# A change to a kernel

A Trainium2 kernel in raw Bass. Each change is traced through the code before it is run; then its result is given, and at the end why.

## The inputs

From the reference program:

~~~python
D_MODEL = 1024
BATCH = 1
SEQ = 512
DEPTH = 2
D_PLE = 256
D_LRU = 3 * D_MODEL // 4
D_RET = 3 * D_MODEL // 4
D_SGU = D_MODEL // 2
D_MIX = D_LRU + D_RET + D_SGU
LRU_BLOCKS = 8
LRU_BLOCK_DIM = D_LRU // LRU_BLOCKS
CONV_WIDTH = 4
LRU_C = 8.0
RET_HEADS = 6
RET_HEAD_DIM = D_RET // RET_HEADS
RET_CHUNK = 128
ROPE_BASE = 10000.0
SGU_GROUPS = 4
SGU_GROUP_DIM = D_SGU // SGU_GROUPS
SGU_CHUNK = 128
D_IN = 2 * D_LRU + 4 * D_RET + 3 * D_SGU
EPS = 1e-6
_first_inputs = first_inputs
_narrow_inputs = first_inputs
DEPTH_2 = 1
GRID_W = 64
CTX_LEN = 256
HEAD_DIM = 128
N_Q_HEADS = 4
N_KV_HEADS = 2
Q_PER_KV = N_Q_HEADS // N_KV_HEADS
ATTN_WIDTH = N_Q_HEADS * HEAD_DIM
KV_WIDTH = N_KV_HEADS * HEAD_DIM
AXIS_DIM = HEAD_DIM // 2
ROPE_THETA = 10000.0
Q_BLOCK = 128
CONV_WIDTH_2 = D_MODEL - ATTN_WIDTH
CONV_K = 3
MIX_WIDTH = ATTN_WIDTH + CONV_WIDTH_2
Q_END = ATTN_WIDTH
K_END = Q_END + KV_WIDTH
KV_END = K_END + KV_WIDTH
CB_END = KV_END + CONV_WIDTH_2
N_EXPERTS = 32
def setup_inputs(seed=0):
    out = dict(first_inputs(seed))
    for name, value in second_inputs(seed + 1).items():
        if name != "x":
            out[name + "_2"] = value
    return out
def setup_inputs(seed=0):
    import zlib
    import numpy as np
    out = dict(_drawn_inputs(seed))
    spreads = {}
    factors = {'lru_b_a': 4.919,
     'lru_b_x': 2.79,
     'g_norm2_2': 3.917,
     'g_q_2': 2.812,
     'b_router_2': 4.48,
     'b_gate_up_2': 6.141,
     'b_down_2': 22.208}
    for name, (base, spread) in spreads.items():
        noise = np.random.default_rng([zlib.crc32(name.encode()), seed]).standard_normal(out[name].shape)
        drawn = base * np.exp(spread * noise) if base else spread * noise
        out[name] = __import__('jax').numpy.asarray(drawn.astype(out[name].dtype))
    for name, factor in factors.items():
        out[name] = (out[name] * factor).astype(out[name].dtype)
    return out
~~~

## The kernel

This version passes the check below. Parts that the changes do not touch are left out, as marked.

~~~python
from contextlib import ExitStack
import numpy as np
import concourse.bass as bass
from concourse import mybir
F32 = mybir.dt.float32
F32R = mybir.dt.float32r
I32 = mybir.dt.int32
U32 = mybir.dt.uint32
ALU = mybir.AluOpType
ACT = mybir.ActivationFunctionType
AX = mybir.AxisListType
N_CONST = 6
# ... lines 13 to 15 left out
P = 128
S = 512
D = 1024
DK = D // P
ST = S // P
L = 2
LRU_T = 768 // P
LRU_BLOCK = 96
HEADS = 6
CONV = 4
SGU_G = 4
CTX = 256
QH, KVH = 4, 2
KEYS = S + CTX
KT = KEYS // P
E_N, TOP = 32, 4
DFF = 1024
LIMIT, ALPHA = 7.0, 1.702
BLOCKS = 48
LISTS = BLOCKS + 2
ACC_ROWS = S + P
UNIT = 4096
HALF = UNIT // 2
HALVES = 12
RAW, SPLIT = 6, 4
# ... lines 41 to 46 stand in the diff
    v, a, n = "V", "A", iter(range(1, 100))
    col = lambda pool, *names: [(g, True, pool, g) for g in names]
    def partial(name, count, last):
        return [(f"{name}.{q}", True, "part", next(n)) if q < count - 1 else (f"{name}.{q}", True, a, last)
                for q in range(count)]
    out = col(a, "xl0", "xl1", "xl2") + col(v, "gl0") + col(a, "xl3", "xl4", "xl5") + \
        col(v, *(f"gl{i}" for i in range(1, 6)))
    for g, count in ((0, 4), (1, 2)):
        out += [(f"lru{g}.{w}", False, a, f"i{3 * g + 2}") for w in range(2)]
        out += partial(f"v{g}", count, f"v{g}.{ST - 1}")
        out += col(v, *(f"gr{i}" for i in (range(2) if g == 0 else range(2, 6))))
    for h in range(HEADS):
        out += col(v, f"q{h}", f"k{h}")
    out += partial("vs", 4, f"vs{ST - 1}")
    out += col(v, *(f"gs{i}" for i in range(4)), *(f"u{i}" for i in range(4)))
    out += partial("wo", 16, f"w{DK - 1}")
    out += col(a, *(f"g{i}" for i in range(DK)))
    out += [(f"ple{i}", False, v, f"p{DK - 1}") for i in range(4)]
    return out, next(n) - 1
def tail_pieces():
# ... lines 67 to 136 left out
def build(nc, io):
    ctx = ExitStack()
    with ctx:
        def sb(name, shape, dt=F32):
            return ctx.enter_context(nc.sbuf_tensor(name, shape, dt))
        def sem(name):
            return ctx.enter_context(nc.semaphore(name))
        hT = sb("hT", [P, DK, S])
        ident = sb("ident", [P, P])
        ones = sb("ones", [P, P])
        before = sb("before", [P, P])
        cst = sb("cst", [P, C_END])
        brt = sb("router_bias", [P, E_N])
        cond = sb("cond", [P, DK, 2])
        tri = sb("tri", [P, P])
        par_all = sb("par_all", [P, L, NPAR])
        par = sb("par", [P, NPAR])
        par2 = sb("par2", [P, NPAR2])
        mv = sb("mv", [P, ST, 2])
        bn = sb("bn", [P, ST, 6])
        small = sb("small", [P, 64])
        ada = sb("ada", [P, 48, 2])
        coef = sb("coef", [P, 3, DK])
        list_tok = sb("slot_tokens", [P, LISTS], I32)
        list_gate = sb("slot_gates", [P, LISTS])
        lst = sb("lst", [P, 2, 2], I32)
        rows_i = sb("rows_i", [P, 2], I32)
        np_i = sb("np_i", [1, 1], I32)
        be_r = sb("be_r", [1, LISTS], I32)
        scr_size = 17700
        early = ExitStack()
        mix = early.enter_context(nc.sbuf_tensor("mix", [P, 16, S], F32))
        pieces = early.enter_context(nc.sbuf_tensor("pieces", [P, A_RAW, PIECE], F32))
        wps = early.enter_context(nc.sbuf_tensor("pieces_split", [P, A_SPLIT, 2, PIECE], F32R))
        ys = early.enter_context(nc.sbuf_tensor("y_split", [P, 2, DK, S], F32R))
        scr = early.enter_context(nc.sbuf_tensor("scr", [P, scr_size], F32))
        early.close()
        early = ExitStack()
        early.enter_context(nc.sbuf_tensor("tiles_0_3", [P, 4, S], F32))
        hcs = early.enter_context(nc.sbuf_tensor("context_split", [P, 2, DK, CTX], F32R))
# ... lines 177 to 183 stand in the diff
        h_sb = sb("hidden", [P, D])
        act_buf = sb("act_buf", [P, 3, S])
        b_split = sb("bias_split", [P, 3 * D], F32R)
        sel = sb("expert_rows", [P, 2, P], F32R)
        be_bc = sb("block_experts", [P, LISTS])
        xg, y_sb = xgy[:, 0:2, :], xgy[:, 2:4, :]
        b_raw = xgy[0:2 * E_N, 0:3, :].rearrange("p a b -> p (a b)")
        place = h_sb[:].rearrange("p (s k q) -> p s k q", s=2, k=TOP)
        flat = act_buf[:].rearrange("p a b -> p (a b)")
        owner = flat[:, 0:2 * TOP * 3 * LISTS].rearrange("p (s k c b) -> p s k c b", s=2, k=TOP, c=3)
        reached = flat[:, 2 * TOP * 3 * LISTS:2 * TOP * 3 * LISTS + TOP * (LISTS + 1)].rearrange("p (k b) -> p k b", k=TOP)
        at_ = 2 * TOP * 3 * LISTS + TOP * (LISTS + 1)
        first_past, rem = flat[:, at_:at_ + TOP], flat[:, at_ + TOP:at_ + 2 * TOP]
        empty = flat[:, at_ + 2 * TOP:at_ + 2 * TOP + LISTS]
        glu, thb, lin = (act_buf[:, i, :] for i in range(3))
        ps = ctx.enter_context(nc.psum_tensor("ps", [P, 8, 512], F32))
        def carve(at, *dims):
            n = int(np.prod(dims))
            assert at[0] + n <= scr_size, at
            v = scr[:, at[0]:at[0] + n]
            at[0] += n
            if len(dims) == 2:
                v = v.rearrange("p (a b) -> p a b", a=dims[0])
            return v
# ... lines 208 to 254 left out
        h2n = carve(at, ST, D)
        assert at[0] <= 6 * D
        h2_dram = nc.dram_tensor("h2_rows", [S, D], F32, kind="Internal").ap()
        acc_dram = nc.dram_tensor("acc_rows", [ACC_ROWS, D], F32, kind="Internal").ap()
# ... lines 259 to 362 left out
        ATT_SCALE = float(P) ** -0.5
        SH1, SC1, GT1, SH2, SC2, GT2 = range(0, 48, 8)
        def tail_sp(sp):
            for t in range(A_RAW, len(TAIL)):
                sp.wait_ge(*piece_done(L, t - A_RAW, tail=True))
                sp.dma_start(pieces[:, t % A_RAW, :], io["pieces"][L * NP + t]).then_inc(p_in[t % A_RAW], 16)
            bias_sp(sp)
            for t in range(ST):
                sp.wait_ge(h2n_ready, t + 1)
                sp.dma_start(h2_dram[t * P:(t + 1) * P, :], h2n[:, t, :]).then_inc(h2_out, 16)
            experts_sp(sp)
        def tail_pe(pe, mm):
# ... lines 375 to 387 left out
            def features(pool, g, name, rows, cols=S):
# ... lines 389 to 392 left out
                for k in range(DK):
                    for a, b in PRODUCTS:
                        m = mm(out, w[:, a, k, :], rows[:, b, k, :], k == 0 and a + b == 0, k == DK - 1 and a == 1)
                m.then_inc(pool.full, 1)
            def by_token(g, rows, t):
                pe.wait_ge(BA.free, BA.reusable(0, g))
                for k in range(DK):
                    w = wps[:, T_AT[f"v{k // 4}"] % A_SPLIT].rearrange("p c (k n) -> p c k n", k=4)
                    for a, b in PRODUCTS:
                        m = mm(ps[:, BA.bank(g), 0:256], rows[:, b, k, t * P:(t + 1) * P], w[:, a, k % 4, :],
                               k == 0 and a + b == 0, k == DK - 1 and a == 1)
                m.then_inc(BA.full, 1)
            def group(pool, g, pairs, out=None, cols=S):
                pe.wait_ge(pool.free, pool.reusable(0, g))
                out = ps[:, pool.bank(g), 0:cols] if out is None else out
                for j, (a, b) in enumerate(pairs):
                    m = mm(out, a, b, j == 0, j == len(pairs) - 1)
                m.then_inc(pool.full, 1)
            def sums(pool, g, first, n, free_n=True, cols=S):
                pe.wait_ge(pool.free, pool.reusable(0, g))
                for k in range(n):
                    pe.wait_ge(sq2_ready, first + k + 1)
                    m = mm(ps[:, pool.bank(g), 0:cols], ones[:], sq2[:, (first + k) % 2, 0:cols], k == 0, k == n - 1)
# ... lines 416 to 421 left out
            def modulation(j):
                g = f"ar{j}"
                pe.wait_ge(BA.free, BA.reusable(0, g))
                for c in range(4):
                    w = direct(f"ada{j}.{c}")
                    for k in range(DK):
                        m = mm(ps[0:2, BA.bank(g), c * P:(c + 1) * P], cond[:, k, :], w[:, k, :], k == 0, k == DK - 1)
# ... lines 429 to 473 left out
            def scores(n):
# ... lines 475 to 478 left out
                mm(ps[:, b, :], q, kTa[:, h // 2, 0:S], True, True)
                mm(ps[:, b + 1, 0:CTX], q, kTa[:, h // 2, S:KEYS], True, True).then_inc(sc_full, 1)
# ... lines 481 to 492 left out
            for n in range(QH * ST):
# ... lines 494 to 496 left out
                if n % ST == ST - 1:
                    h = n // ST
                    pe.wait_ge(pt_ready, n + 1)
                    for j in range(KT):
                        m = mm(ps[:, 5, :], vall[:, j, (h // 2) * P:(h // 2 + 1) * P], eT[:, j, :], j == 0, j == KT - 1)
# ... lines 502 to 512 left out
            for t in range(ST):
                for k in range(DK):
                    m = mm(ps[:, CV.bank(g), t * E_N:(t + 1) * E_N], h2T[:, k, t * P:(t + 1) * P], w[:, k, :],
# ... lines 516 to 527 left out
            for t in range(ST + 1):
                for t2 in range(min(t + 1, ST)):
                    lhs = before[:] if t2 == t else ones[:]
                    m = mm(ps[:, CV.bank(g), t * E_N:(t + 1) * E_N], lhs, chosen[:, t2, :], t2 == 0, t2 == min(t, ST - 1))
# ... lines 532 to 534 left out
            for t in range(ST):
                pe.wait_ge(onehot_ready, t + 1)
                for k in range(TOP):
                    m = mm(ps[:, CV.bank(g), 0:3 * LISTS], place[:, t % 2, k, :],
                           owner[:, t % 2, k].rearrange("p c b -> p (c b)"), t + k == 0, t + k == ST + TOP - 2)
                m.then_inc(onehot_used if t < ST - 1 else CV.full, 1)
            experts_pe(pe, mm)
        def tail_act(act, squares, root):
            sk = dict(rd=sq2_ready, fr=sq2_free)
            def copy(out, pool, g, cols=S):
                act.wait_ge(pool.full, pool.done(0, g))
                nc.scalar.activation(out, ps[:, pool.bank(g), 0:cols], ACT.Copy).then_inc(pool.free, 1)
# ... lines 547 to 549 left out
            def rows(j):
# ... lines 551 to 553 left out
                nc.scalar.activation(arow[:, j % 2, :], ps[0:2, BA.bank(f"ar{j}"), :], ACT.Copy).then_inc(arow_ready, 1)
                act.drain().then_inc(BA.free, 1)
            ahead_of = Ahead(A_SPLIT)
            def ahead(n):
                for i in ahead_of.up_to(n + A_SPLIT, len(T_SPLIT)):
                    act.wait_ge(*last_use(0, TAIL[T_SPLIT[i - A_SPLIT]]))
                    act.wait_ge(*landed(L, T_SPLIT[i]))
                    nc.scalar.activation(wps[:, i % A_SPLIT, 0], pieces[:, T_SPLIT[i] % A_RAW, :],
                                         ACT.Copy).then_inc(p_high, 1)
            def mixed_high(k):
                nc.scalar.activation(ys[:, 0, k, :], mix[:, 8 + k, :], ACT.Copy).then_inc(mixh, 1)
            root(A, "next", L - 1, 0, D, std2, ready=std2_ready, free=std2_free, per=0)
            act.drain().then_inc(A.free, 1)
            for i in range(1, A_SPLIT):
                act.wait_ge(*landed(L, i))
                nc.scalar.activation(wps[:, i, 0], pieces[:, i % A_RAW, :], ACT.Copy).then_inc(p_high, 1)
# ... lines 570 to 573 left out
            root2(BA, "cnorm", 1, D, cols=CTX)
            squares(DK, DK, lambda k: hT[:, k, :], f_ready, lambda k: k + 1, sq2, free_at=DK - 2, **sk)
            root2(BA, "xnorm", 2, D)
# ... lines 577 to 624 left out
            for n in range(QH * ST):
# ... lines 626 to 630 left out
                nc.scalar.activation(prob[:, n % 2, :], s_, ACT.Exp, bias=small[:, c:c + 1],
                                     scale=ATT_SCALE, accum_out=small[:, c + 3:c + 4]).then_inc(exp_ready, 1)
# ... lines 633 to 642 left out
            root2(CA, "norm2", 11, D)
# ... lines 644 to 654 left out
        def turned_copy(act, n):
# ... lines 656 to 658 left out
            nc.scalar.activation(eT[:, :, t * P:(t + 1) * P], src, ACT.Copy).then_inc(pt_ready, 1)
        def tail_dve(dve, inverse, rope):
# ... lines 661 to 690 left out
            for k in range(DK):
                dve.wait_ge(ch_ready, k + 1)
                nc.vector.scalar_tensor_tensor(hcs[:, 1, k, :], ctxT[:, k, :], ada[:, SH1 + k, 1:2],
                                               hcs[:, 0, k, :].bitcast(F32), ALU.add, ALU.subtract).then_inc(cmm_ready, 1)
            def shifted_low(k):
                dve.wait_ge(y2h_ready, k + 1)
                nc.vector.scalar_tensor_tensor(ys[:, 1, k, :], tmp2[:, k % 4, :], ada[:, SH1 + k, 0:1],
                                               ys[:, 0, k, :].bitcast(F32), ALU.add, ALU.subtract).then_inc(y2_ready, 1)
# ... lines 699 to 783 left out
            for t in range(ST):
                nc.vector.max_index(ix8[:, t, :].bitcast(U32), mx8[:, t, :], logits[:, t, :])
                nc.vector.tensor_scalar(gates[:, t, :], mx8[:, t, 0:TOP], mx8[:, t, 0:1], None, ALU.subtract)
# ... lines 787 to 810 left out
            nc.vector.tensor_tensor(pbase, pend, nblk, ALU.subtract)
# ... lines 812 to 831 left out
            dve.sem_inc(low, 2)
# ... lines 833 to 847 left out
            for t in range(ST):
                slot, own = slotf[:, t * TOP:(t + 1) * TOP], owner[:, t % 2]
                wide = lambda v: v.unsqueeze(2).to_broadcast([P, TOP, LISTS])
                nc.vector.tensor_tensor(reached, edges, slot.unsqueeze(2).to_broadcast([P, TOP, LISTS + 1]), ALU.is_le)
# ... lines 852 to 854 left out
                nc.vector.reduce_sum(first_past, reached, AX.X)
                nc.vector.tensor_tensor(own[:, :, 0, :], reached[:, :, 0:LISTS], reached[:, :, 1:LISTS + 1], ALU.subtract)
                dve.drain()
                nc.vector.scalar_tensor_tensor(rem, first_past, -float(P), slot, ALU.mult, ALU.add)
                nc.vector.tensor_tensor(own[:, :, 1, :], own[:, :, 0, :], wide(token[:, t, :]), ALU.mult)
                nc.vector.tensor_tensor(own[:, :, 2, :], own[:, :, 0, :], wide(gates[:, t, :]), ALU.mult)
                dve.drain()
                nc.vector.tensor_tensor(place[:, t % 2], cst[:, C_NEG:C_TOKEN].unsqueeze(1).to_broadcast([P, TOP, P]),
                                        rem.unsqueeze(2).to_broadcast([P, TOP, P]), ALU.is_equal)
                dve.drain().then_inc(onehot_ready, 1)
            x = full(CV, "lists")[:, 0:3 * LISTS].rearrange("p (c b) -> p c b", c=3)
            nc.vector.tensor_scalar(empty, x[:, 0, :], -1.0, 1.0, ALU.mult, ALU.add)
            nc.vector.tensor_copy(list_gate[:], x[:, 2, :])
            dve.drain()
            nc.vector.scalar_tensor_tensor(list_tok[:], empty, q_(par2, "dump"), x[:, 1, :], ALU.mult, ALU.add)
            dve.drain().then_inc(list_ready, 1)
            dve.sem_inc(CV.free, 1)
            experts_dve(dve)
        raw_in = [sem(f"half_in{j}") for j in range(RAW)]
# ... lines 874 to 879 stand in the diff
        glu_ready, th2_ready, act_ready = sem("glu_ready"), sem("tanh_ready"), sem("act_ready")
        ye_ready, scattered = sem("ye_ready"), sem("scattered")
# ... lines 882 to 887 stand in the diff
        def raw_landed(b, p):
            at_ = FIRST + p
            before_ = sum(1 for m in (0, 1) if m % RAW == at_ % RAW and m < at_)
            before_ += sum(1 for m in range(FIRST, at_) if m % RAW == at_ % RAW)
            return raw_in[at_ % RAW], 16 * (2 * b + before_ + 1)
        def bias_sp(sp):
            sp.wait_ge(CV.full, CV.done(0, "w7"))
            for i in range(2):
                sp.dma_start(b_raw[i * E_N:(i + 1) * E_N, :], io["b_moe"]).then_inc(bias_in, 16)
        def bias_act(act):
            act.wait_ge(bias_in, 32)
            nc.scalar.activation(b_split[0:2 * E_N, :], b_raw, ACT.Copy).then_inc(bias_high, 1)
        def bias_pool(pool):
            pool.drain()
            nc.gpsimd.memset(b_split[2 * E_N:P, :].bitcast(F32), 0.0)
            pool.drain()
            pool.wait_ge(bias_high, 1)
            nc.gpsimd.tensor_tensor(b_split[E_N:2 * E_N, :], b_raw[E_N:2 * E_N, :],
                                    b_split[E_N:2 * E_N, :].bitcast(F32), ALU.subtract).then_inc(bias_split, 1)
            pool.drain()
            nc.gpsimd.memset(xgy[:], 0.0)
            pool.drain()
        def experts_sp(sp):
            sp.wait_ge(be_ready, 1)
            n = block_pairs(sp)
            sp.wait_ge(CV.full, CV.done(0, "pos"))
            sp.wait_ge(CA.full, CA.n)
            def expert(b):
                return sp.value_load(be_r[0:1, bass.ds(b, 1)], min_val=0, max_val=E_N - 1)
            def load(e, n_, j, q):
                sp.dma_start(raw[:, n_ % RAW, :].unsqueeze(1),
                             io["w_moe"][bass.ds(6 * e + j, 1), :, q * HALF:(q + 1) * HALF]
                             .rearrange("a p n -> p a n")).then_inc(raw_in[n_ % RAW], 16)
            e = expert(0)
            for q in range(2):
                load(e, q, 0, q)
            with sp.Fori(0, n) as i:
                for s in range(2):
# ... lines 926 to 932 stand in the diff
            n = block_pairs(pe)
            pe.wait_ge(CA.free, CA.n + len(CA.banks))
            pe.wait_ge(CV.free, CV.n + len(CV.banks))
            def turn(src, bank):
                for j in range(4):
                    m = pe.transpose(ps[:, bank, j * P:(j + 1) * P], src[:, j * P:(j + 1) * P], ident[:])
                return m
            def turn_rows(s):
                turn(xg[:, s, 0:S], 6)
                turn(xg[:, s, S:D], 7).then_inc(t_full, 1)
            def bias(j, s):
                mm(ps[:, j, :], sel[:, s, :], b_split[:, j * S:(j + 1) * S], True, False)
            def half(n_, slot, j, q, s, inc=1):
                rows = xgT[:, s] if j < 4 else hTe[:]
                w = wsp[:, slot % SPLIT]
                pe.wait_ge(high, n_ + 1)
                for k in range(4):
                    at_ = (4 * q + k) * P
                    for part in range(2):
                        mm(ps[:, j, :], rows[:, part, at_:at_ + P], w[:, 0, k * S:(k + 1) * S], False, False)
                pe.wait_ge(low, n_ + 3)
                for k in range(4):
                    at_ = (4 * q + k) * P
# ... lines 956 to 961 stand in the diff
            pe.wait_ge(sel_ready, 1)
            bias(0, 0)
            pe.wait_ge(t_out, 1)
            half(0, 0, 0, 0, 0)
            half(1, 1, 0, 1, 0, inc=3)
            with pe.Fori(0, n) as i:
                for s in range(2):
# ... lines 969 to 975 stand in the diff
                    pe.wait_ge(xg_in[1 - s], 16 * (i + s) + 16)
                    turn_rows(1 - s)
                    run(1)
                    bias(2, s)
                    run(2)
                    run(3)
# ... lines 982 to 994 stand in the diff
                    bias(0, 1 - s)
                    run(8)
# ... lines 997 to 1012 stand in the diff
                nc.scalar.activation(dst, src, ACT.Copy, scale=scale).then_inc(t_high, 1)
            def take_out(s):
                nc.scalar.activation(y_sb[:, s, :], ps[:, 4:6, :].rearrange("p a b -> p (a b)"), ACT.Copy,
                                     scale=lst[:, s, 1:2].bitcast(F32)).then_inc(ye_ready, 1)
            act.wait_ge(CA.full, CA.n)
            act.wait_ge(CV.full, CV.done(0, "pos"))
            for p in range(2):
                high_part(p, p, (raw_in[p], 16))
            turned_high(xgT[:, 0, 0, :], 6, 2, 1)
# ... lines 1022 to 1036 stand in the diff
                        if p == 5:
                            turned_high(xgT[:, 1 - s, 0, :], 6, 2, 3 * b + 2)
# ... lines 1039 to 1055 stand in the diff
                nc.vector.scalar_tensor_tensor(dst, src, scale, high_.bitcast(F32), ALU.mult,
                                               ALU.subtract).then_inc(t_out, 1)
            def select(b, s):
                nc.vector.tensor_scalar(sel[:, s, :], be_bc[:, bass.ds(b, 1)].to_broadcast([P, P]),
                                        q_(par2, "part32"), None, ALU.is_equal).then_inc(sel_ready, 1)
            def clipped_gate(b, at_):
                dve.wait_ge(used, half_at(b, -3 if at_ == 0 else 3) + 1)
                nc.vector.tensor_scalar(glu, ps[:, 2 * at_, :], LIMIT, None, ALU.min).then_inc(glu_ready, 1)
            def hidden_rows(b, at_):
                dve.wait_ge(used, half_at(b, 1 if at_ == 0 else 5) + 1)
                nc.vector.tensor_scalar(lin, ps[:, 2 * at_ + 1, :], LIMIT, -LIMIT, ALU.min, ALU.max)
                dve.wait_ge(th2_ready, 2 * b + at_ + 1)
                nc.vector.scalar_tensor_tensor(glu, thb, 1.0, glu, ALU.add, ALU.mult)
                dve.drain()
                nc.vector.scalar_tensor_tensor(h_sb[:, at_ * S:(at_ + 1) * S], lin, 1.0, glu, ALU.add,
                                               ALU.mult).then_inc(act_ready, 1)
                dve.drain()
            dve.sem_inc(act_ready, 2)
# ... lines 1074 to 1085 stand in the diff
                            select(b + 1, 1 - s)
# ... lines 1087 to 1101 stand in the diff
            pool.wait_ge(h2_out, 16 * ST)
            pool.wait_ge(acc_init, 16 * (ACC_ROWS // P))
            pool.wait_ge(list_ready, 1)
            def fetch(b, s):
                nc.gpsimd.tensor_copy(rows_i[:, s:s + 1], list_tok[:, bass.ds(b, 1)])
                pool.drain()
                nc.gpsimd.indirect_dma_start(out=xg[:, s, :], out_offset=None, in_=h2_dram[:, :],
                                             in_offset=bass.IndirectOffsetOnAxis(ap=rows_i[:, s:s + 1].bitcast(U32), axis=0),
                                             bounds_check=S - 1, oob_is_err=False).then_inc(xg_in[s], 16)
            def take_list(b, s):
                nc.gpsimd.tensor_copy(lst[:, s, 0:1], list_tok[:, bass.ds(b, 1)])
                nc.gpsimd.tensor_copy(lst[:, s, 1:2].bitcast(F32), list_gate[:, bass.ds(b, 1)])
                pool.drain()
                pool.sem_inc(lst_ready, 1)
            def add_rows(s, at):
                pool.wait_ge(ye_ready, at)
                pool.sem_inc(pool_turns, 1)
                nc.gpsimd.indirect_dma_start(out=acc_dram[:, :],
                                             out_offset=bass.IndirectOffsetOnAxis(ap=lst[:, s, 0:1].bitcast(U32), axis=0),
                                             in_=y_sb[:, s, :], in_offset=None, compute_op=ALU.add).then_inc(scattered, 16)
            fetch(0, 0)
            fetch(1, 1)
            take_list(BLOCKS, 1)
            take_list(0, 0)
            with pool.Fori(0, n) as i:
                for s in range(2):
                    b = 2 * i + s
                    pool.wait_ge(t_full, 3 * b + 1)
                    pool.sem_inc(pool_turns, 1)
                    fetch(b + 2, s)
                    add_rows(1 - s, b + 1)
                    pool.wait_ge(scattered, 16 * b + 16)
                    pool.sem_inc(pool_turns, 1)
                    take_list(b + 1, 1 - s)
            add_rows(1, 2 * n + 1)
            pool.wait_ge(scattered, 32 * n + 16)
            for s in range(2):
                pool.wait_ge(xg_in[s], 16 * n + 16)
            pool.sem_inc(z_ready, 1)
# ... lines 1141 to 1147 stand in the diff
                sp.wait_ge(fin_ready, DK + k + 1)
                sp.dma_start(io["out"][k * P:(k + 1) * P, :], hT[:, k, :]).then_inc(out_done, 16)
            sp.wait_ge(out_done, 16 * DK)
        def final_pe(pe, mm):
            pe.wait_ge(acc_in, 16 * ST)
            pe.wait_ge(z_ready, 1)
            for k in range(DK):
                g = f"t{k}"
                pe.wait_ge(DV.free, DV.reusable(0, g))
                for t in range(ST):
                    m = pe.transpose(ps[:, DV.bank(g), t * P:(t + 1) * P], accn[:, t, k * P:(k + 1) * P], ident[:])
                m.then_inc(DV.full, 1)
            for k in range(DK):
                pe.wait_ge(sq3_ready, k + 1)
                m = mm(ps[:, 6, :], ones[:], xg_flat[:, k * S:(k + 1) * S], k == 0, k == DK - 1)
            m.then_inc(sq3_ready, 1)
        def final_act(act):
            act.drain()
            for k in range(DK):
                act.wait_ge(fin_ready, k + 1)
                nc.scalar.activation(xg_flat[:, k * S:(k + 1) * S], hT[:, k, :], ACT.Square).then_inc(sq3_ready, 1)
            act.wait_ge(sq3_ready, DK + 1)
            nc.scalar.activation(glu, ps[:, 6, :], ACT.Sqrt, bias=EPSC, scale=1.0 / D).then_inc(std3_ready, 1)
# ... lines 1171 to 1187 left out
        def _(sp):
            for kt in range(DK):
                sp.dma_start(hT[:, kt, :], io["xT"][kt * P:(kt + 1) * P, :]).then_inc(x_in, 16)
            for n in range(A_RAW):
                sp.dma_start(pieces[:, n, :], io["pieces"][n]).then_inc(p_in[n], 16)
            with sp.Fori(0, L) as layer:
                for n in range(NP):
                    if n == L_SPLIT[L_AT["q0"]]:
                        sp.wait_ge(h_ready, (2 * layer + 1) * DK)
                        one = bass.ds(layer, 1)
                        sp.dma_start(lngb[:, 0:1, :], io["ln_g"][one].partition_broadcast(P)).then_inc(sgu_in, 16)
                        sp.dma_start(lngb[:, 1:2, :], io["ln_b"][one].partition_broadcast(P)).then_inc(sgu_in, 16)
                        sp.dma_start(bsb.unsqueeze(1), io["b_s"][one].partition_broadcast(P)).then_inc(sgu_in, 16)
                        sp.dma_start(wsT.unsqueeze(1), io["wsT"][one].rearrange("a p g n -> p a g n")).then_inc(sgu_in, 16)
                    sp.wait_ge(*piece_done(layer, n))
                    sp.dma_start(pieces[:, n % A_RAW, :].unsqueeze(1),
                                 io["pieces"][bass.ds(layer * NP + (n + A_RAW), 1)]
                                 .rearrange("a p n -> p a n")).then_inc(p_in[n % A_RAW], 16)
            tail_sp(sp)
        @block.tensor
        def _(pe):
            pe.wait_ge(const_in, 16 * N_CONST)
            def mm(out, lhsT, rhs, start, stop):
                return pe.matmul(out, lhsT, rhs, start=start, stop=stop)
            def norm_sums(pool, g, layer, first, n, ready, free, buf, cols=S, per=NSQ):
                pe.wait_ge(pool.free, pool.reusable(layer, g))
                for k in range(n):
                    pe.wait_ge(ready, layer * per + first + k + 1)
                    m = mm(ps[:, pool.bank(g), 0:cols], ones[:], buf[:, (first + k) % 2, 0:cols], k == 0, k == n - 1)
# ... lines 1217 to 1219 left out
            def next_sum(layer, k):
                pe.wait_ge(sq_ready, layer * NSQ + NSQ + k + 1)
                m = mm(ps[:, A.bank("next"), :], ones[:], sq[:, k % 2, :], k == 0, k == DK - 1)
# ... lines 1223 to 1228 left out
            with pe.Fori(0, L) as layer:
# ... lines 1230 to 1234 left out
                def project(pool, g, first=None):
# ... lines 1236 to 1239 left out
                    for k in range(DK):
                        if first is not None:
                            pe.wait_ge(yl_pool if k % 2 else y_ready, layer * DK + first // 2 + k // 2 + 1)
                        for b in range(2):
                            mm(out, w[:, 0, k, :], ys[:, b, k, :], k == 0 and b == 0, False)
                    low_of(n)
                    for k in range(DK):
                        m = mm(out, w[:, 1, k, :], ys[:, 0, k, :], False, k == DK - 1)
                    m.then_inc(pool.full, 1)
                def natural(name, piece, count, cols):
                    per = DK // count
                    for q in range(count):
                        n = L_AT[f"{piece}.{q}"]
                        w = high_of(n).rearrange("p c (k n) -> p c k n", k=per)
                        for t in range(ST):
                            if q == 0:
                                pe.wait_ge(A.free, A.reusable(layer, name(t)))
                            for k in range(per):
                                for b in range(2):
                                    mm(ps[:, A.bank(name(t)), 0:cols], ys[:, b, q * per + k, t * P:(t + 1) * P],
                                       w[:, 0, k, :], q + k + b == 0, False)
                        low_of(n)
                        for t in range(ST):
                            for k in range(per):
                                m = mm(ps[:, A.bank(name(t)), 0:cols], ys[:, 0, q * per + k, t * P:(t + 1) * P],
# ... lines 1265 to 1275 left out
                for g in range(2):
                    pe.wait_ge(xc_ready, layer * 6 + 3 * g + 3)
                    wbd = [direct(f"lru{g}.{wi}")[:, 0:7 * P].rearrange("p (n m) -> p n m", n=7) for wi in range(2)]
                    for m in range(3):
                        ks = [(n, k) for n, (k, mm_) in enumerate(PAIRS) if mm_ == m]
                        for wi, wn in enumerate(("r", "i")):
                            name = f"{wn}{3 * g + m}"
                            pe.wait_ge(A.free, A.reusable(layer, name))
                            for j, (n, k) in enumerate(ks):
                                x = mm(ps[:, A.bank(name), :], wbd[wi][:, n, :], xc[:, 3 * g + k, :],
# ... lines 1286 to 1292 left out
                def scores(g):
                    pe.wait_ge(qk_ready, layer * HEADS + g + 1)
                    for c in (0, 1, 3, 2):
# ... lines 1296 to 1298 left out
                        x = mm(ps[:, V.bank(name), first:first + S - c * P],
# ... lines 1300 to 1302 left out
                for h in range(HEADS + 1):
# ... lines 1304 to 1317 left out
                    for c in range(ST):
# ... lines 1319 to 1321 left out
                        x = mm(ps[:, V.bank(f"o{g}"), c * P:S], vnat[:, c, g * P:(g + 1) * P],
# ... lines 1323 to 1332 left out
                for g in range(SGU_G):
                    name = f"mx{g}"
                    pe.wait_ge(V.free, V.reusable(layer, name))
                    for c in range(ST):
                        x = mm(ps[:, V.bank(name), c * P:(c + 1) * P], vs[:, c, g * P:(g + 1) * P],
# ... lines 1338 to 1340 left out
                for k in range(16):
# ... lines 1342 to 1346 left out
                    for m, (pool, g) in enumerate(w_of):
                        if k == 0:
                            pe.wait_ge(pool.free, pool.reusable(layer, g))
                        for b in range(2):
                            mm(ps[:, pool.bank(g), :], w[:, 0, m * P:(m + 1) * P], ys[:, b, k % DK, :],
                               k == 0 and b == 0, False)
                        if k == 15:
                            mm(ps[:, pool.bank(g), :], w[:, 1, m * P:(m + 1) * P], ys[:, 0, k % DK, :],
                               False, True).then_inc(pool.full, 1)
                    if k < 15:
                        low_of(n)
                        for m, (pool, g) in enumerate(w_of):
                            x = mm(ps[:, pool.bank(g), :], w[:, 1, m * P:(m + 1) * P], ys[:, 0, k % DK, :], False, False)
# ... lines 1360 to 1365 left out
                for m in range(DK):
                    g = f"p{m}"
                    pe.wait_ge(V.free, V.reusable(layer, g))
                    for k in range(2):
                        x = mm(ps[:, V.bank(g), :], wp[k][:, m * P:(m + 1) * P], pT[k][:, 0:S], k == 0, k == 1)
# ... lines 1371 to 1377 left out
            tail_pe(pe, mm)
        @block.scalar
        def _(act):
# ... lines 1381 to 1388 left out
            nc.scalar.activation(cond[:], q_(par2, "cond", 0, 2 * DK).rearrange("p (k c) -> p k c", k=DK), ACT.Tanh,
                                 scale=0.5).then_inc(prep_a, 1)
# ... lines 1391 to 1399 left out
            def root(pool, g, layer, i, width, out, cols=S, ready=None, free=None, per=NSTD):
                act.wait_ge(pool.full, pool.done(layer, g))
                act.wait_ge(free or std_free, layer * per + i + 1)
                nc.scalar.activation(out[:, i % 2, 0:cols], ps[:, pool.bank(g), 0:cols], ACT.Sqrt,
                                     bias=EPSC, scale=1.0 / width).then_inc(ready or std_ready, 1)
            squares(0, DK, lambda k: hT[:, k, :], h_ready, lambda k: k + 1, sq)
            act.wait_ge(*landed(0, 0))
            nc.scalar.activation(wps[:, 0, 0], pieces[:, 0, :], ACT.Copy).then_inc(p_high, 1)
            with act.Fori(0, L) as layer:
                ahead_of = Ahead(A_SPLIT)
                def ahead(name):
                    for n in ahead_of.up_to(L_AT[name] + A_SPLIT, NS + A_SPLIT):
# ... lines 1412 to 1414 left out
                        nc.scalar.activation(wps[:, n % A_SPLIT, 0], pieces[:, at_ % A_RAW, :],
                                             ACT.Copy).then_inc(p_high, 1)
                def normalised_high(first):
                    for k in range(DK):
                        act.wait_ge(yn_ready, layer * 2 * DK + first + k + 1)
                        nc.scalar.activation(ys[:, 0, k, :], tmp[:, k % 4, :], ACT.Copy).then_inc(yh_ready, 1)
# ... lines 1421 to 1426 left out
                nc.scalar.activation(std[:, 0, :], ps[:, A.bank("next"), :], ACT.Sqrt, bias=EPSC,
                                     scale=1.0 / D).then_inc(std_ready, 1)
                act.drain().then_inc(A.free, 1)
                for n in range(1, A_SPLIT):
                    act.wait_ge(*landed(layer, n))
                    nc.scalar.activation(wps[:, n, 0], pieces[:, n % A_RAW, :], ACT.Copy).then_inc(p_high, 1)
                normalised_high(0)
                def gate(g, tile, i):
                    nc.scalar.activation(mix[:, tile, :], full(V, g), ACT.Tanh, scale=0.5).then_inc(th_ready, 1)
                for u in range(2):
                    for j in range(3):
# ... lines 1438 to 1441 left out
                        nc.scalar.activation(xl[:, i % 2, 4:4 + S], x, ACT.Copy).then_inc(xl_ready, 1)
# ... lines 1443 to 1449 left out
                for g in range(2):
                    if g == 1:
                        act.wait_ge(lru_done, layer * 6 + 3)
                    for m in range(3):
                        i = 3 * g + m
                        nc.scalar.activation(mix[:, 9 + m, :], full(A, f"r{i}"), ACT.Tanh, scale=0.5,
                                             bias=par[:, PC["b_a"] + i:PC["b_a"] + i + 1]).then_inc(A.free, 1)
                        nc.scalar.activation(tmp[:, m, :], full(A, f"i{i}"), ACT.Tanh, scale=0.5,
# ... lines 1458 to 1465 left out
                    for t in range(ST):
                        cols = 512 if g == 0 else 256
                        nc.scalar.activation(vnat[:, t, 512 * g:512 * g + cols], full(A, f"v{g}.{t}")[:, 0:cols],
                                             ACT.Copy).then_inc(A.free, 1)
# ... lines 1470 to 1495 left out
                for t in range(ST):
                    x = full(A, f"vs{t}")
                    nc.scalar.activation(vs[:, t, :], x, ACT.Copy).then_inc(A.free, 1)
# ... lines 1499 to 1506 left out
                for k in range(16):
# ... lines 1508 to 1516 left out
                    nc.scalar.activation(ys[:, 0, k % DK, :], mix[:, k, :], ACT.Copy).then_inc(mixh, 1)
# ... lines 1518 to 1520 left out
                root(A, "norm2", layer, 7, D, std)
# ... lines 1522 to 1524 left out
                for m in range(DK):
                    ahead(f"g{min(m, 4)}")
                    nc.scalar.activation(mix[:, m, :], full(A, f"g{m}"), ACT.Tanh, scale=0.5).then_inc(A.free, 1)
# ... lines 1528 to 1532 left out
        def _(dve):
# ... lines 1534 to 1551 left out
            nc.vector.tensor_tensor(prep_c, prep_e, prep_c, ALU.subtract)
# ... lines 1553 to 1611 left out
            def normalised(gain, r, base, half_base):
                def low(k):
                    dve.wait_ge(yh_ready, base + k + 1)
                    nc.vector.tensor_tensor(ys[:, 1, k, :], tmp[:, k % 4, :], ys[:, 0, k, :].bitcast(F32),
                                            ALU.subtract).then_inc(y_ready, 1)
                for k in range(DK):
# ... lines 1618 to 1621 left out
                    if k >= 1 and k % 2:
                        low(k - 1)
                        dve.drain()
                dve.drain().then_inc(std_free, 1)
            with dve.Fori(0, L) as layer:
# ... lines 1627 to 1736 left out
                for t in range(ST):
                    nc.vector.tensor_scalar(vs[:, t, :], vs[:, t, :], mv[:, t, 0:1], small[:, 4 + t:5 + t],
                                            ALU.subtract, ALU.mult)
# ... lines 1740 to 1775 left out
        def _(pool):
# ... lines 1777 to 1782 left out
            def low_part_of(count, n, at_):
                pool.wait_ge(p_high, count)
                nc.gpsimd.tensor_tensor(wps[:, n % A_SPLIT, 1], pieces[:, at_ % A_RAW, :],
                                        wps[:, n % A_SPLIT, 0].bitcast(F32), ALU.subtract).then_inc(p_low, 1)
            def mixed_low(count, k, tile):
                pool.wait_ge(mixh, count)
                nc.gpsimd.tensor_tensor(ys[:, 1, k, :], mix[:, tile, :], ys[:, 0, k, :].bitcast(F32),
                                        ALU.subtract).then_inc(mixl, 1)
            for n in range(A_SPLIT):
                low_part_of(n + 1, n, n)
            with pool.Fori(0, L) as layer:
                def odd_lows(first):
                    for k in range(1, DK, 2):
                        pool.wait_ge(yh_ready, layer * 2 * DK + first + k + 1)
                        nc.gpsimd.tensor_tensor(ys[:, 1, k, :], tmp[:, k % 4, :], ys[:, 0, k, :].bitcast(F32),
                                                ALU.subtract).then_inc(yl_pool, 1)
# ... lines 1799 to 1819 left out
def constants():
# ... lines 1821 to 1827 left out
    half = np.arange(64, dtype=f)
    inv = (f(10000.0) ** (-half / f(64))).astype(f)
# ... lines 1830 to 1836 left out
    return {
# ... lines 1838 to 1843 left out
        "zeros": np.zeros((P, D), f),
# ... lines 1845 to 1851 left out
def layout(x):
# ... lines 1853 to 1900 left out
    for half in range(2):
        for part in range(2):
            w_moe[:, 2 * half + part] = gu[:, :, :, part, half].transpose(0, 2, 1, 3)
        w_moe[:, 4 + half] = dn[:, :, :, half].transpose(0, 2, 1, 3)
# ... lines 1905 to 1924 left out
def kernel(**inputs):
    import concourse.bacc as bacc
    from concourse.bass_utils import run_bass_kernel_spmd as run
# ... lines 1928 to 1931 left out
    io["out"] = nc.dram_tensor("out_T", (D, S), F32, kind="ExternalOutput").ap()
    build(nc, io)
    r = run(nc, [arrays], core_ids=[0])
    return np.ascontiguousarray(np.asarray(r.results[0]["out_T"]).T).reshape(1, S, D)
~~~

## The check

Each version is built for the chip and then run in the instruction-level simulator with its race detector on. The run must end, and the outputs must be finite and agree with the reference within bounds. A version can fail by a data race, a semaphore race, a deadlock, NaN or inf, wrong values, a read of memory that it has not written, or a refusal by the build. The simulator fills memory that was never written with NaN and refuses most reads of bytes that still belong to an earlier tile. The race detector takes semaphore waits and drains, with what follows from them, as order. Queue order serves between TensorE's matmuls and transposes, except in the row-tile case below; on another engine it does not order a compute instruction's write after an earlier compute instruction's read, whatever the distance. It also counts as data races, when nothing orders them, two engines on one PSUM bank and 32-partition quadrant, reads included; two matmuls from different row tiles of one tiling mode into one bank and quadrant; and two Pool instructions in which different Q7 cores both read or both write the same 16 partitions, the cores being counted from each operand's start partition. A wait on an engine's compute instruction covers its earlier compute instructions. Most reads of SBUF or PSUM bytes last written under another tensor's name are refused, padding included.

## Change 1, to the kernel above

~~~diff
--- before.py
+++ after.py
@@ -41,6 +41,7 @@
 TURN = [(1, 0, 0), (1, 1, 0), (2, 0, 0), (2, 1, 0), (3, 0, 0), (3, 1, 0),
         (4, 0, 0), (5, 0, 0), (0, 0, 1), (0, 1, 1), (4, 1, 0), (5, 1, 0)]
 FIRST = 4
+SPLITS = 10
 PIECE = UNIT // 4
 A_RAW, A_SPLIT = 5, 4
 def layer_pieces():
@@ -177,7 +178,8 @@
         early.close()
         raw = sb("raw", [P, RAW, HALF])
         wsp = sb("w_split", [P, SPLIT, 2, HALF], F32R)
-        hTe = sb("hidden_T", [P, 2, D], F32R)
+        hTe = sb("hidden_T", [P, 2, S], F32R)
+        hTw = sb("hidden_T_whole", [P, S])
         xgT = sb("rows_T", [P, 2, 2, D], F32R)
         sb("routing_end", [P, D])
         xgy = sb("rows", [P, 4, D])
@@ -874,6 +876,7 @@
         bias_in, bias_high, bias_split = (sem(n) for n in ("bias_in", "bias_high", "bias_split"))
         lst_ready, xg_in = sem("slots_ready"), [sem(f"rows_in{s}") for s in range(2)]
         high, low = sem("high_ready"), sem("low_ready")
+        whole_ready = sem("hidden_whole")
         used = sem("half_used")
         t_full, t_high, t_out = sem("t_full"), sem("t_high"), sem("t_out")
         sel_ready = sem("sel_ready")
@@ -882,6 +885,7 @@
         acc_in, fin_ready, out_done, z_ready = sem("acc_in"), sem("fin_ready"), sem("out_done"), sem("z_ready")
         sq3_ready, std3_ready = sem("sq3_ready"), sem("std3_ready")
         half_at = lambda b, p: HALVES * b + FIRST + p
+        split_at = lambda b, p: SPLITS * b + 2 + p
         def block_pairs(eng):
             eng.wait_ge(np_ready, 1)
             return eng.value_load(np_i[0:1, 0:1], min_val=1, max_val=BLOCKS // 2)
@@ -926,7 +930,10 @@
                     b = 2 * i + s
                     e, e_next = expert(b), expert(b + 1)
                     for p, (j, q, after) in enumerate(TURN):
-                        sp.wait_ge(low, half_at(b, p) - RAW + 3)
+                        if p in (4, 5):
+                            sp.wait_ge(used, half_at(b, p) - RAW + 1)
+                        else:
+                            sp.wait_ge(low, SPLITS * b + p + 1 if p < RAW else split_at(b, p - RAW) + 3)
                         load(e_next if after else e, FIRST + p, j, q)
             final_sp(sp, n)
         def experts_pe(pe, mm):
@@ -956,6 +963,12 @@
                     m = mm(ps[:, j, :], rows[:, 0, at_:at_ + P], w[:, 1, k * S:(k + 1) * S], False,
                            q == 1 and k == 3)
                 m.then_inc(used, inc)
+            def whole(b, p, j):
+                w = raw[:, (FIRST + p) % RAW, :]
+                pe.wait_ge(*raw_landed(b, p))
+                for k in range(4):
+                    m = mm(ps[:, j, :], hTw[:, k * P:(k + 1) * P], w[:, k * S:(k + 1) * S], False, k == 3)
+                m.then_inc(used, 1)
             pe.wait_ge(bias_split, 1)
             pe.wait_ge(xg_in[0], 16)
             turn_rows(0)
@@ -969,7 +982,7 @@
                     b = 2 * i + s
                     def run(p):
                         j, q, after = TURN[p]
-                        half(half_at(b, p), FIRST + p, j, q, (s + after) % 2)
+                        half(split_at(b, p), SPLITS * s + 2 + p, j, q, (s + after) % 2)
                     pe.wait_ge(act_ready, 2 * b + 2)
                     bias(1, s)
                     run(0)
@@ -982,13 +995,13 @@
                     bias(3, s)
                     run(4)
                     pe.wait_ge(act_ready, 2 * b + 3)
-                    pe.wait_ge(t_out, 3 * b + 2)
+                    pe.wait_ge(t_out, 2 * b + 2)
                     turn(h_sb[:, 0:S], 6).then_inc(t_full, 1)
                     run(5)
                     pe.wait_ge(ye_ready, b + 1)
                     bias(4, s)
                     bias(5, s)
-                    pe.wait_ge(t_out, 3 * b + 3)
+                    pe.wait_ge(t_out, 2 * b + 3)
                     run(6)
                     run(7)
                     pe.wait_ge(sel_ready, b + 2)
@@ -997,16 +1010,15 @@
                     pe.wait_ge(act_ready, 2 * b + 4)
                     turn(h_sb[:, S:D], 7).then_inc(t_full, 1)
                     run(9)
-                    pe.wait_ge(t_out, 3 * b + 4)
-                    run(10)
-                    run(11)
+                    pe.wait_ge(whole_ready, b + 1)
+                    whole(b, 10, 4)
+                    whole(b, 11, 5)
             final_pe(pe, mm)
         def experts_act(act):
             n = block_pairs(act)
-            def high_part(n_, p, landed_):
+            def high_part(slot, p, landed_):
                 act.wait_ge(*landed_)
-                nc.scalar.activation(wsp[:, p % SPLIT, 0], raw[:, p % RAW, :], ACT.Copy).then_inc(
-                    high, 3 if p == 1 else 1)
+                nc.scalar.activation(wsp[:, slot % SPLIT, 0], raw[:, p % RAW, :], ACT.Copy).then_inc(high, 1)
             def turned_high(dst, bank, wide, at, scale=1.0):
                 act.wait_ge(t_full, at)
                 src = ps[:, bank:bank + wide, :].rearrange("p a b -> p (a b)")
@@ -1022,15 +1034,15 @@
             with act.Fori(0, n) as i:
                 for s in range(2):
                     b = 2 * i + s
-                    for p in range(HALVES):
+                    for p in range(SPLITS):
                         if p == 8:
-                            turned_high(hTe[:, 0, 0:S], 6, 1, 3 * b + 3, 0.5)
-                        act.wait_ge(used, half_at(b, p) - SPLIT + 1)
-                        high_part(half_at(b, p), FIRST + p, raw_landed(b, p))
+                            turned_high(hTe[:, 0, :], 6, 1, 3 * b + 3, 0.5)
+                        act.wait_ge(used, half_at(b, p - SPLIT) + 1 if p >= SPLIT else HALVES * b + 1 + p // 3)
+                        high_part(SPLITS * s + 2 + p, FIRST + p, raw_landed(b, p))
                         if p == 1:
                             act.wait_ge(glu_ready, 2 * b + 1)
                             nc.scalar.activation(thb, glu, ACT.Tanh, scale=ALPHA / 2).then_inc(th2_ready, 1)
-                        if p == 3:
+                        if p == 4:
                             act.wait_ge(lst_ready, b + 1)
                             act.wait_ge(used, HALVES * b + FIRST)
                             take_out(1 - s)
@@ -1039,17 +1051,19 @@
                         if p == 7:
                             act.wait_ge(glu_ready, 2 * b + 2)
                             nc.scalar.activation(thb, glu, ACT.Tanh, scale=ALPHA / 2).then_inc(th2_ready, 1)
-                    turned_high(hTe[:, 0, S:D], 7, 1, 3 * b + 4, 0.5)
+                    act.wait_ge(t_full, 3 * b + 4)
+                    nc.scalar.activation(hTw[:], ps[:, 7, :], ACT.Copy, scale=0.5).then_inc(whole_ready, 1)
             act.wait_ge(lst_ready, 2 * n + 1)
             act.wait_ge(used, HALVES * 2 * n + FIRST)
             take_out(1)
             final_act(act)
         def experts_dve(dve):
             n = block_pairs(dve)
-            def low_part(n_, p):
+            def low_part(n_, slot, p):
                 dve.wait_ge(high, n_ + 1)
-                nc.vector.tensor_tensor(wsp[:, p % SPLIT, 1], raw[:, p % RAW, :], wsp[:, p % SPLIT, 0].bitcast(F32),
-                                        ALU.subtract).then_inc(low, 3 if p == 1 else 1)
+                w = wsp[:, slot % SPLIT]
+                nc.vector.tensor_tensor(w[:, 1], raw[:, p % RAW, :], w[:, 0].bitcast(F32),
+                                        ALU.subtract).then_inc(low, 1)
             def turned_low(dst, high_, bank, wide, at, scale=1.0):
                 dve.wait_ge(t_high, at)
                 src = ps[:, bank:bank + wide, :].rearrange("p a b -> p (a b)")
@@ -1074,12 +1088,12 @@
             nc.vector.memset(ps[:, 4:6, :], 0.0)
             select(0, 0)
             for p in range(2):
-                low_part(p, p)
+                low_part(p, p, p)
             turned_low(xgT[:, 0, 1, :], xgT[:, 0, 0, :], 6, 2, 1)
             with dve.Fori(0, n) as i:
                 for s in range(2):
                     b = 2 * i + s
-                    for p in range(HALVES):
+                    for p in range(SPLITS):
                         if p == 1:
                             clipped_gate(b, 0)
                         if p == 3:
@@ -1087,15 +1101,14 @@
                         if p == 5:
                             hidden_rows(b, 0)
                         if p == 6:
-                            turned_low(xgT[:, 1 - s, 1, :], xgT[:, 1 - s, 0, :], 6, 2, 3 * b + 2)
+                            turned_low(xgT[:, 1 - s, 1, :], xgT[:, 1 - s, 0, :], 6, 2, 2 * b + 2)
                         if p == 7:
                             clipped_gate(b, 1)
                         if p == 8:
-                            turned_low(hTe[:, 1, 0:S], hTe[:, 0, 0:S], 6, 1, 3 * b + 3, 0.5)
+                            turned_low(hTe[:, 1, :], hTe[:, 0, :], 6, 1, 2 * b + 3, 0.5)
                         if p == 9:
                             hidden_rows(b, 1)
-                        low_part(half_at(b, p), FIRST + p)
-                    turned_low(hTe[:, 1, S:D], hTe[:, 0, S:D], 7, 1, 3 * b + 4, 0.5)
+                        low_part(split_at(b, p), SPLITS * s + 2 + p, FIRST + p)
             final_dve(dve, n)
         def experts_pool(pool):
             n = block_pairs(pool)
@@ -1141,7 +1154,7 @@
         accn = mix[:, 0:DK, :].rearrange("p a b -> p (a b)").rearrange("p (t n) -> p t n", t=ST)
         def final_sp(sp, n):
             sp.wait_ge(z_ready, 1)
-            sp.wait_ge(low, HALVES * 2 * n + FIRST + 2)
+            sp.wait_ge(low, SPLITS * 2 * n + 4)
             for t in range(ST):
                 sp.dma_start(accn[:, t, :], acc_dram[t * P:(t + 1) * P, :]).then_inc(acc_in, 16)
             for k in range(DK):
~~~

### Trace

1. Hunks in order.
- `SPLITS = 10` is new.
- `hTe` shrinks to [P,2,S]; `hTw` [P,S] F32 is new. Later addresses move.
- `whole_ready` and `split_at` are new.
- SP load waits use `used` for p 4, 5 and new `low` counts otherwise.
- PE gains `whole`: `raw` slots 2 and 3, banks 4 and 5, one `used` each. Split slots and `t_out` counts change.
- ACT: `high` rises by 1 per part, loop of 10, take_out moves to p 4, `hTw` copied from bank 7.
- DVE: loop of 10, `low` by 1, `t_high` and `t_out` twice per block.
- `final_sp` waits for 20n+4.

2. Counts of `high` and `low`. Two initial parts give high=2. `dve.sem_inc(low, 2)` plus two gives low=4. Split n_ ends at high n_+1 and low n_+3, which `half` waits for. Block 0, p=0 is n_=2: high 3, low 5. Block 1, p=0 is n_=12: high 13, low 15. Total low is 4+20n, equal to the wait in `final_sp`. These agree.

3. Split slots. The global index is 20i+10s+2+p and 20 is a multiple of 4, so `SPLITS * s + 2 + p` gives the same slot modulo 4 on PE, ACT and DVE. For p≥4, ACT waits `half_at(b, p-SPLIT)+1`, the user of the same slot. For p=0..3 the previous users are positions 6..9 of block b-1, finished at used 12b-1, 12b, 12b+1, 12b+2. The waits are 12b+1, 12b+1, 12b+1, 12b+2: enough. At b=0, p=2 needs `half(0)` (used 1) and p=3 needs `half(1)` (used 4); both are covered.

4. Raw slots. The slot is (4+p)%6, and twelve loads per block keep it fixed. p=0..3 replace positions 6..9 of block b-1, whose low counts are 10b+1..10b+4, exactly `SPLITS*b+p+1`. p=4 and 5 replace positions 10 and 11, read only by PE: used 12b+3 and 12b+4, exactly the new waits. p=6..11 replace positions 0..5: `split_at(b,p-6)+3`. At b=0, p=4 needs used≥3, met by `inc=3`. The low wait covers the ACT read, since DVE waits `high` first.

5. Does the PE wait on `raw_in` mix increments? For p=10, slot 2, `before_` counts index 8, so the wait is 32b+32. The p=10 load follows the low part of p=4, hence that landing. The next load there waits for `used` from `whole`, after the PE wait. No other increment can meet it.

6. Values in `whole`. Position 10 is (4,1,0), formerly rows (4+k)*P of `hTe`. `hTw` holds the h_sb S:D transpose scaled 0.5, so k*P selects the same rows. Position 11 does this for bank 5. Positions 6 and 7 have q=0 and stay below S in `hTe`. `bias` starts both banks; `whole` accumulates and stops at k=3. Both its operands are fp32 in SBUF. `modulation` likewise multiplies fp32 operands. The Trainium skill gives no rule against fp32 and float32r matmuls sharing a bank.

7. Turn counts. `t_full` still rises three times per block: 3b+2, 3b+3, 3b+4. ACT raises `t_high` to 2b+2 and 2b+3; DVE waits and raises `t_out` alike. PE waits 2b+2 before bank 6 is rewritten and 2b+3 before position 6. Block 1 gives 4 and 5. Bank 7 has `hTw` as its only later reader, and PE waits `whole_ready` b+1 before leaving the block, hence before the next `turn_rows`.

8. Reuse of `hTw`. ACT rewrites it at the end of block b. PE read it last in `whole(b-1,11)`, which raises used to 12b+4. ACT waited for that before take_out at p=4. Closed.

9. Is there a cycle? take_out(b) needs used 12b+4; ACT already waited 12b+5 for its p=4 part. PE needs `ye_ready` only after run(5), whose high part needs just positions 0 and 1. DVE p=6 needs the ACT turn after p=5, and PE is then past run(4). DVE hidden_rows(b,1) at p=9 precedes low 9 and needs the tanh at ACT p=7. ACT then waits t_full 3b+4, which needs act_ready only. SP p=4 waits on block b-1 alone. No cycle.

10. Addresses, in bytes per partition from the start of `mix`. Early: mix 32768, pieces 20480, wps 32768, ys 32768, so `scr` starts at 118784. Late, before the change: raw 49152, w_split 65536 (114688), hTe 8192 (122880), xgT 16384 (139264), routing_end 4096, so `rows` (xgy) starts at 143360. That is 118784 + 6·1024·4, exactly the bound in `assert at[0] <= 6 * D`. The pad `routing_end` keeps `xgy` above the carved routing data ending in `h2n`.

11. After the change: hTe ends at 118784, hTw at 120832, xgT at 137216, routing_end at 141312. `xgy` now starts there, at scr float 5632, while the assert still permits h2n up to float 6144. Does anything touch those bytes while `h2n` lives? `bias_sp` DMAs into `b_raw`, rows 0..63 of xgy, after group w7; `bias_pool` does `nc.gpsimd.memset(xgy[:], 0.0)`. Neither waits for `h2_out`. SP later sends `h2n[:, t, :]` to DRAM behind `h2n_ready` only. If h2n reaches past float 5632, its t=3 tail shares bytes with the Pool memset, and no printed line orders that memset against h2n's writer.

12. How far does h2n reach? It takes 4096 floats; what is carved before it is left out. Without the pad the old boundary was float 5120, so the pad suggests an end above 5120, safe only up to 5632. Nothing printed settles this. h_sb, act_buf and b_split also move 2048 bytes down over scr, with their rivals left out. The late tensors take less space in total, so no refusal for size.

13. Weighing. The new semaphore counts, slots, banks and values all close; the riskiest new pipeline access, PE reading `raw` in `whole`, closes by the `used` wait in SP. What remains is the moved start of `xgy`: the printed bound of 6*D no longer protects h2n from the early memset. That fault is possible rather than certain, since the carved size is unseen. If it is met, it shows first as a race between the Pool memset (or the bias DMA) and h2n's accesses. The forecast leans narrowly to that data race.

Verdict before the run: it fails with a data race (chance of passing: 47 in 100).

### Result

The version failed with a data race.

~~~text
RaceCondition: Single-core race (core 0)
WRITE(scr) without proper synchronization with prior op READ(rows) which is Pool instruction #249, but this WRITE is only synchronized with Pool instructions through #247.
Prior Instruction I-10362 :  PL TensorTensor wait:S[bias_high]>=1 out=[dt.float32r@bias_split_set+98304:[[3072, 32], [1, 3072]]] in=[dt.float32@rows_set+131072:[[4096, 32], [1, 3072]], dt.float32@bias_split_set+98304:[[3072, 32], [1, 3072]]] op=AluOpType.subtract  update:S[bias_split]++1
Current Instruction I-7864 : ACT Activation wait:S[ca_full]>=9 out=[dt.float32@scr_set+5309:[[17700, 128], [1, 512]]] in=[dt.float32@ps_set+3072:[[4096, 128], [1, 512]], 0, 1, 0] func=ActivationFunctionType.Copy  update:S[ca_free]++1
~~~

## Trying a fix

Step 11 found the moved start of `xgy`, tensor `rows`, now at scr float 5632. Its rival differs: `bias_pool`'s subtract reads `b_raw[E_N:2 * E_N, :]` (offset 131072), while ACT's write covers floats 5309 to 5820. The 2048 bytes lost from `hTe` must return, preferably before `xgT`.

~~~diff
--- before.py
+++ after.py
@@ -181,4 +181,5 @@
         hTe = sb("hidden_T", [P, 2, S], F32R)
         hTw = sb("hidden_T_whole", [P, S])
+        sb("hidden_end", [P, S])
         xgT = sb("rows_T", [P, 2, 2, D], F32R)
         sb("routing_end", [P, D])
~~~

The pad ends at 122880, so `xgT` and everything behind it, `xgy` at 143360 included, return to their old addresses. The reported write ends at float 5820, below 6144. The space total equals that of the passing version. Only `hTe` and `hTw` differ, inside bytes of the old `hTe`, and both are first written after the lists are ready. The counts close in the trace; a left-out final wait or a hidden pipeline race remains the risk. Chance of passing: 82 in 100.

The patched version passed the check.

The pass confirms that restoring the old start of `xgy` cures this fault, with no added wait; the patched version was not run on a chip. It gives up the 2048 bytes that the change had freed. The cause says "The 2048 bytes lost from `hTe`", but `hTe` loses 4096 and `hTw` gives back 2048, so 2048 is the net shift.

## Why change 1 failed

The deciding rule is that a later write on another engine needs a wait that covers the earlier read, and between two engines the check's race detector takes only waits and drains, with what follows from them, as order. In the kernel before the change, separate addresses protected this pair: `rows` began at float 6144, so the ACT copy stayed clear of it. The shared part is 189 floats on partitions 32 to 63. Which carved tensor the copy fills is left out.

The Trainium skill's architecture overview calls unsynchronised concurrent access to the same memory a real hazard. A chip can be harmed too: a bias row can be overwritten before it is read, or the Pool `memset` can zero data that ACT has just copied.

The trace in hindsight. Step 11 decided it, with `rows` starting at float 5632, below the 6144 bound.

Step 13 expects the wrong pair: "a race between the Pool memset (or the bias DMA) and h2n's accesses". The reported access on the Pool side is the subtract's read of `b_raw`, and the result does not show whether the ACT copy writes `h2n`.

Step 9 says "PE is then past run(4)". The ACT part p=5 waits only for `half_at(b, 1) + 1`, which is 12b+6, so PE is past run(1). That wait still comes from earlier work, and no cycle follows.

Step 12 rested on left-out carve sizes. The result shows that data in `scr` reaches at least float 5820, above 5632. It does not show where `h2n` ends.

To carry over. When a tensor that sits over a closed scope's scratch area is resized or inserted, recompute in bytes the start of every later tensor, and compare it with the bound that the scratch code asserts, since a pad and a fixed assert do not follow the move.
